# A change to a kernel

A Trainium2 kernel in raw Bass. Each change is traced through the code before it is run; then its result is given, and at the end why.

## The inputs

From the reference program:

~~~python
D_MODEL = 1024
BATCH = 1
SEQ = 256
DEPTH = 2
CTX_LEN = 256
GRID_W = 64
MLA_HEADS = 8
QK_NOPE_DIM = 64
QK_ROPE_DIM = 32
QK_HEAD_DIM = QK_NOPE_DIM + QK_ROPE_DIM
V_HEAD_DIM = 64
Q_LORA_RANK = 256
KV_LORA_RANK = 128
MLA_OUT = MLA_HEADS * V_HEAD_DIM
CONV_DIM = 512
CONV_K = 3
IN_SPLITS = [Q_LORA_RANK,
             Q_LORA_RANK + KV_LORA_RANK,
             Q_LORA_RANK + KV_LORA_RANK + QK_ROPE_DIM,
             Q_LORA_RANK + KV_LORA_RANK + QK_ROPE_DIM + CONV_DIM,
             Q_LORA_RANK + KV_LORA_RANK + QK_ROPE_DIM + 2 * CONV_DIM]
D_IN = Q_LORA_RANK + KV_LORA_RANK + QK_ROPE_DIM + 3 * CONV_DIM
KV_COL_START = Q_LORA_RANK
KV_COL_END = Q_LORA_RANK + KV_LORA_RANK + QK_ROPE_DIM
MIX_WIDTH = MLA_OUT + CONV_DIM
D_FF = 2816
N_MOD = 9
ROPE_BASE = 10000.0
EPS = 1e-6
Q_BLOCK = 128
ATTN_SCALE = 1.0 / math.sqrt(QK_HEAD_DIM)
DEPTH_2 = 1
D_MIX = D_MODEL
ML_HEADS = 4
ML_HEAD_DIM = 128
ML_WIDTH = ML_HEADS * ML_HEAD_DIM
HG_HEADS = 4
CONV_W = 3
def setup_inputs(seed=0):
    out = dict(first_inputs(seed))
    for name, value in second_inputs(seed + 1).items():
        if name != "x":
            out[name + "_2"] = value
    return out
def setup_inputs(seed=0):
    import zlib
    import numpy as np
    out = dict(_drawn_inputs(seed))
    spreads = {}
    factors = {'ctx': 3.245,
     'b_ada': 3.037,
     'q_norm_w': 8.0,
     'kv_norm_w': 8.0,
     'norm1_w_2': 2.976,
     'mlstm_norm_w_2': 14.704,
     'hgrn_lb_logits_2': 8.0,
     'hgrn_norm_w_2': 3.113,
     'norm2_w_2': 6.541}
    for name, (base, spread) in spreads.items():
        noise = np.random.default_rng([zlib.crc32(name.encode()), seed]).standard_normal(out[name].shape)
        drawn = base * np.exp(spread * noise) if base else spread * noise
        out[name] = __import__('jax').numpy.asarray(drawn.astype(out[name].dtype))
    for name, factor in factors.items():
        out[name] = (out[name] * factor).astype(out[name].dtype)
    return out
~~~

## The kernel

This version passes the check below. Parts that the changes do not touch are left out, as marked.

~~~python
from contextlib import ExitStack
import numpy as np
import concourse.bass as bass
from concourse import mybir
F32 = mybir.dt.float32
F32R = mybir.dt.float32r
U32 = mybir.dt.uint32
ACT = mybir.ActivationFunctionType
ALU = mybir.AluOpType
AX_X = mybir.AxisListType.X
P = 128
D = 1024
# ... lines 13 to 36 left out
    at, where = 0, {}
# ... lines 38 to 70 left out
COND_STEP = 9
def _column_steps():
    steps = {}
    for name, first in (("10", 3), ("20", 2), ("11", 2)):
        for p in range(first, UP):
            steps[f"up{name}", p] = 1 if p == 2 else 2
# ... lines 77 to 80 left out
    steps["up11", COND_STEP - 2], steps["up11", COND_STEP - 1], steps["up11", COND_STEP] = 1, 0, 0
# ... lines 82 to 85 left out
def _order():
    order = []
    for i in range(DEPTH):
        for n in (1, 2):
            name = f"{n}{i}"
            order += [(f"up{name}", p) for p in range(UP)]
# ... lines 92 to 95 left out
    order += [("up", j) for j in range(UP)] + [("down", j) for j in range(4 * len(GROUPS))]
    return order
ORDER = _order()
AT = {unit: at for at, unit in enumerate(ORDER)}
N_UNITS = len(ORDER)
def _columns_behind():
    behind, n = {}, 0
    for unit in ORDER:
        of, j = unit
        counts = [COLUMN_STEPS.get((of, j), 0)] if of.startswith("up") else \
# ... lines 106 to 108 left out
    assert n == len(COLUMNS) and COLUMNS[sum(len(behind[at]) for at in range(AT["up11", COND_STEP]))] == ("mod", 0)
# ... lines 110 to 120 left out
def build_program(nc, stream, sides_in, columns_in, cond_in, x_in, ctx2_in, params_in, consts_in, out, until=None):
    with ExitStack() as stack:
# ... lines 123 to 146 left out
        with ExitStack() as shared:
            h_hi = shared.enter_context(nc.sbuf_tensor("h_hi", [P, KC, T], F32R))
            h_lo = shared.enter_context(nc.sbuf_tensor("h_lo", [P, KC, T], F32R))
            hidden_hi = shared.enter_context(nc.sbuf_tensor("hidden_hi", [P, FC, T], F32R))
            hidden_lo = shared.enter_context(nc.sbuf_tensor("hidden_lo", [P, FC, T], F32R))
        h = sb("h", [P, 2 * KC, T])
        arena = sb("arena", [P, 2 * FC, T])
        bank = [stack.enter_context(nc.psum_tensor(f"bank{b}", [P, 512], F32)) for b in range(8)]
        sems = {}
        def sem(name):
            if name not in sems:
                sems[name] = stack.enter_context(nc.semaphore(name))
            return sems[name]
        def param(name, a=0, n=None):
            first, width = PARAMS[name]
            return params[:, first + a:first + a + (width - a if n is None else n)]
        def const(name, a=0, n=None, rows=P):
            first, width = CONSTS[name]
            held, first = (consts, first) if first < EARLY_CONSTS else (late, first - EARLY_CONSTS)
            return held[0:rows, first + a:first + a + (width - a if n is None else n)]
        ident, ones = const("ident"), const("ones")
        unit_full = [sem(f"unit_full{s}") for s in range(RING)]
        side_full = [sem(f"side_full{j}") for j in range(SCALE_UNITS)]
        X_PARTS = 4
        x_full = [sem(f"x_full{j}") for j in range(X_PARTS)]
        side_raw = [arena[:, a:a + 4, :].rearrange("p a t -> p (a t)") for a in (0, 4, 8, 22, 26, 30)]
        side_raw += [column_slots[:, :, :].rearrange("p s d -> p (s d)"), late[:, 0:KC * UNIT]]
        side_raw = [a.rearrange("p (k n) -> p k n", k=KC) for a in side_raw]
        column_full = [sem(f"column_full{s}") for s in range(COLUMN_RING)]
        column_done = sem("column_done")
        unit_begun = sem("unit_begun")
        half_begun = sem("half_begun")
        half_high = sem("half_high")
        half_ready = sem("half_ready")
        loaded = sem("inputs_loaded")
        x_updated = sem("x_updated")
        UPDATES = [f"{s}{i}" for i in range(DEPTH) for s in ("ffn1", "mix", "ffn2")]
        BANKED = UPDATES + ["mix_b", "ffn_b"]
        NORMS = [(f"norm{n + 1}{i}", 3 * i + n, CTX if i == DEPTH - 1 and n == 2 else 0)
                 for i in range(DEPTH) for n in range(3)]
        NORMS += [("final1", 3 * DEPTH, CTX), ("norm_a", 3 * DEPTH + 1, CTX), ("norm_b", 3 * DEPTH + 2, CTX),
                  ("final2", 3 * DEPTH + 3, CTX)]
        NORM_AT = {name: n for n, (name, _, _) in enumerate(NORMS)}
        UPDATED = {name: updates for name, updates, _ in NORMS}
        START = {name: t0 for name, _, t0 in NORMS}
        OUT_BANK = (2, 3, 6, 7, 0, 1, 2, 3)
        PAIR_BANKS = ((0, 1), (2, 3), (6, 7))
        ROW_BANK, TURN_BANK = 4, 5
        TURNED_BANK = (6, 7, 0, 1)
        SUM_BANK, SPREAD_BANK = 4, 5
        norm_rms, norm_rinv = small[:, 64:68], small[:, 68:72]
        ADDED = KC - 2
        square_sum = rinv
        norm_diag = rms
        def earlier(name, counts):
            return sum(1 for n, (other, _, t0) in enumerate(NORMS) if n < NORM_AT[name] and counts(other, t0))
# ... lines 203 to 208 stand in the diff
        def adds_before(name):
            return sum(adds(other) for other, _, _ in NORMS[:NORM_AT[name]])
        def sum_bank(name):
            return bank[6 if name == "norm10" else SUM_BANK]
        def raw_parts(name, kc=KC):
            return (1 if START[name] else 2) * kc + sum((1 if START[other] else 2) * KC for other in DELAYED[:DELAYED.index(name)])
        def halves(name):
            return ((1, 0, CTX), (0, CTX, T)) if START[name] == 0 else ((0, CTX, T),)
        THEN = {"norm20": ("in0", 0), "norm30": ("up20", 0), "norm11": ("up11", 0), "norm21": ("in1", 0), "norm31": ("up21", 0)}
        TAIL = FC - KC
        areas = [((lambda kc: h_hi[:, kc, :]), (lambda kc: h_lo[:, kc, :])),
                 ((lambda kc: hidden_hi[:, TAIL + kc, :]), (lambda kc: hidden_lo[:, TAIL + kc, :]))]
        OPERAND_AREA = {"norm10": 1, "norm20": 0, "norm30": 0, "norm11": 1, "norm21": 0, "norm31": 0, "norm_a": 0, "norm_b": 0}
        RAW_AREA = {"norm10": 0, "norm20": 1, "norm30": 1, "norm11": 0, "norm21": 1, "norm31": 1}
        SPILLS = {"10": True, "20": False, "11": True, "21": False, "": False}
        def hidden_parts(name, p):
            if SPILLS[name] and p >= TAIL:
                return h_hi[:, p - TAIL, :], h_lo[:, p - TAIL, :]
            return hidden_hi[:, p, :], hidden_lo[:, p, :]
        RAW_UNITS, FIRST_RAW = 2, 3
        unit_bias = small[:, 84:84 + 4 * FIRST_RAW].rearrange("p (s c) -> p s c", s=2)
        delayed_bias = [[[unit_bias[:, sub, 2 * u + which:2 * u + which + 1] for which in range(2)] for sub in range(2)]
                        for u in range(FIRST_RAW)]
        def raw_units(name):
            return 0 if name not in DELAYED else FIRST_RAW if name == "norm10" else RAW_UNITS
        BIAS_BANK = 5
        norm_scale = rms
        sum_weights = small[:, 96:112].rearrange("p (k w) -> p k w", w=2)
        eps_squared = small[:, 112:113]
        JOINED_BANK, FACTOR_BANK, FINAL_BANK = 5, 4, 7
        def h_before(name):
            return KC * earlier(name, modulated)
        def joint(name):
            return name[:5] in ("norm1", "norm2", "norm3") or name in ("norm_a", "norm_b")
        def sums_done(name):
            return sum(1 for other, _, _ in NORMS[:NORM_AT[name]] if other not in ("final1", "norm_a"))
        def diags_before(name):
            return sum((T - t0) // P for other, _, t0 in NORMS[:NORM_AT[name]] if other not in DELAYED)
        def before_updates(update):
            return KC * (UPDATES.index(update) if update in UPDATES else 3 * DEPTH + 1 + BANKED.index(update) - 3 * DEPTH)
        IN_BANK = (0, 1, 2, 3) + (6, 7, 2, 3) * 3
        ROPE_BANK = (4, 0)
        def full_wait(engine, at):
            engine.wait_ge(unit_full[at % RING], 16 * (at // RING + 1))
        FFNS = ["10", "20", "11", "21"]
        class Chain:
            def __init__(self, engine, name):
                self.engine, self.sem, self.n = engine, sem(name), 0
            def mark(self, instruction):
                self.n += 1
                instruction.then_inc(self.sem, 1)
                return self.n
            def wait(self, n):
                self.engine.wait_ge(self.sem, n)
            def link(self, instruction):
                self.wait(self.mark(instruction))
# ... lines 265 to 364 left out
        def _(sp):
# ... lines 366 to 369 left out
            for n in range(n_units):
# ... lines 371 to 383 left out
                if n == AT["up11", COND_STEP]:
# ... lines 385 to 405 left out
        def _(pe):
# ... lines 407 to 496 left out
            def first_unit(unit, accs, at):
                hi, lo = normed(0, RAW_AREA["norm10"])
                if unit == FIRST_RAW - 1:
                    pe.wait_ge(sem("scale_moved"), 1)
                for sub in range(2):
                    pe.wait_ge(half_high, At.half + 1)
                    buffer = At.half % 2
                    for kc in range(KC):
                        if unit == sub == 0:
                            pe.wait_ge(sem("raw_ready"), raw_parts("norm10", kc + 1))
# ... lines 507 to 518 left out
                    if unit == 1 and sub == 0:
                        sum_squares("norm10")
# ... lines 521 to 524 left out
                    if unit == 1 and sub == 0:
                        spread_scale("norm10")
# ... lines 527 to 616 left out
            def swiglu(name, norm, norm_after):
                f, t0 = FFNS.index(name), START[norm]
                operand = normed(t0, OPERAND_AREA[norm])
                def pair(p):
                    j, at = p % PAIRS, AT[f"up{name}", p]
# ... lines 622 to 624 left out
                    if p < raw_units(norm) and norm == "norm10":
                        first_unit(p, accs, at)
                        return
                    if p < raw_units(norm):
                        raw_unit(norm, p, accs, t0, (None, sem("pair_ready")), at)
                        return
                    if p == raw_units(norm) and norm in DELAYED:
# ... lines 632 to 958 left out
            def conv_ffn():
                def pair(p):
                    j, at = p % PAIRS, AT["up", p]
# ... lines 962 to 995 left out
        def _(act):
# ... lines 997 to 999 left out
            def convert(at, sub, chunks=KC):
                buffer = At.half % 2
                full_wait(act, at)
                if At.half:
                    act.wait_ge(half_begun, At.half)
                nc.scalar.activation(w_hi[:, buffer, 0:chunks, :], raw[at % RING][:, 0:chunks, sub * P:(sub + 1) * P], ACT.Copy)\
                    .then_inc(half_high, 1)
                At.half += 1
# ... lines 1008 to 1058 left out
            def first_norm(first, second, third, fourth, finish_silu):
                name = "norm10"
# ... lines 1061 to 1113 left out
                for kc in range(squared, KC):
                    square(name, kc)
                act.wait_ge(sem("norm_summed"), sums_done(name) + 1)
                nc.scalar.activation(norm_rms[:, 0:(T - t0) // P], bank[SUM_BANK][:, 0:(T - t0) // P], ACT.Sqrt, bias=const("eps"),
                                     scale=1.0 / D).then_inc(sem("rms_ready"), 1)
                if then is not None:
                    convert(*then)
                if not modulated(name, t0):
                    return
                modulated_high(name)
            def modulated_high(name):
                before, hi = h_before(name), areas[OPERAND_AREA[name]][0]
                for kc in range(KC + 1):
                    if kc < KC:
                        act.wait_ge(sem("h_scaled"), before + kc + 1)
                        s, b = modulation(name, kc, 0)
                        nc.scalar.activation(gate_h[:, kc, :], gate_h[:, kc, :], ACT.Identity, bias=b, scale=s).then_inc(sem("h_lat_ready"), 1)
                    if kc > 0:
                        act.wait_ge(sem("h_lat_ready"), before + kc)
                        nc.scalar.activation(hi(kc - 1)[:, CTX:], gate_h[:, kc - 1, :], ACT.Copy).then_inc(sem("h_high"), 1)
            def joined_norm():
                chunks = (T - START["final1"]) // P
                sums = bank[JOINED_BANK][:, 0:2 * chunks].rearrange("p (c w) -> p w c", w=2)
                convert(AT["gate", 0], 0)
                for kc in range(ADDED, KC):
                    square("final1", kc)
                nc.scalar.activation(small[:, 72:73], const("eps"), ACT.Sqrt)
                act.wait_ge(sem("square_added"), adds_before("final1") + KC)
                nc.scalar.activation(norm_rms[:, 0:chunks], sums[:, 1, :], ACT.Sqrt, bias=eps_squared, scale=1.0 / D).then_inc(sem("rms_ready"), 1)
                act.sem_inc(sem("square_ready"), KC)
                nc.scalar.activation(norm_rms[:, chunks:2 * chunks], sums[:, 0, :], ACT.Sqrt, bias=const("eps"), scale=1.0 / D)\
                    .then_inc(sem("rms_ready"), 1)
                act.wait_ge(column_done, sums_before(len(COLUMNS)))
                act.dma_start(late[:, 0:N_CONSTS - EARLY_CONSTS], consts_in[:, EARLY_CONSTS:]).then_inc(sem("late_consts"), 16)
                convert(AT["in", 0], 0)
                modulated_high("norm_a")
            def swiglu(name, norm_name, norm_after):
                f, t0 = FFNS.index(name), START[norm_name]
                def silu(p, j):
                    act.wait_ge(sem("pair_ready"), p + (UP * f + 1))
                    nc.scalar.activation(squares[:, j, t0:], bank[PAIR_BANKS[j][0]][:, 0:T - t0], ACT.Silu).then_inc(sem("silu_ready"), 1)
                def delayed_silu(p=0):
                    act.wait_ge(sem("gate_scaled"), sum(raw_units(other) for other in DELAYED_FFN[:DELAYED_FFN.index(norm_name)]) + p + 1)
                    act.wait_ge(sem("bias_moved"), DELAYED.index(norm_name) + 1)
                    for which, a, b in halves(norm_name):
                        last = nc.scalar.activation(squares[:, p, a:b], squares[:, p, a:b], ACT.Silu, bias=delayed_bias[p][0][which])
                        own.mark(last) if which else None
                    own.wait(own.n)
                    last.then_inc(sem("silu_ready"), 1)
                def high(p, j):
                    act.wait_ge(sem("pair_moved"), p + (UP * f + 4))
                    nc.scalar.activation(hidden_parts(name, p)[0][:, t0:], squares[:, j, t0:], ACT.Copy).then_inc(sem("hidden_high"), 1)
                if norm_name == "norm10":
                    first_norm(*(AT[f"up{name}", p] for p in range(4)), delayed_silu)
                elif norm_name in DELAYED:
                    delayed_norm(norm_name, *(AT[f"up{name}", p] for p in range(3)))
                else:
# ... lines 1171 to 1184 stand in the diff
                        silu(p - 1, (p - 1) % PAIRS)
                    if p + 1 < UP:
                        convert(AT[f"up{name}", p + 1], 0)
                    else:
                        convert(AT[f"down{name}", 0], 0, GROUPS[0])
                    high(p - 1, (p - 1) % PAIRS)
                last = (UP - 1, (UP - 1) % PAIRS)
                down(name, norm_after, lambda: silu(*last), lambda: high(*last), then=THEN.get(norm_after))
            def down(name, norm_after, *ahead, then=None):
                for n in range(2 * 4 * len(GROUPS)):
                    if n + 1 < 2 * 4 * len(GROUPS):
                        at = AT[f"down{name}", (n + 1) // 2]
                        convert(at, (n + 1) % 2, chunks=GROUPS[(n + 1) // 2 % len(GROUPS)])
                    if n < len(ahead):
                        ahead[n]()
                    if name == "21":
                        context_norm(n)
                    if n >= 7 and (n - 7) % (2 * len(GROUPS)) < 2:
                        kc = 2 * ((n - 7) // (2 * len(GROUPS))) + (n - 7) % (2 * len(GROUPS))
                        square(norm_after, kc)
                        if norm_after in DELAYED:
                            raw_high(norm_after, kc)
                if then is not None:
                    convert(AT[then], 0)
            def out_product(name, norm_after, then=None):
                for n in range(8):
                    if n < 7 and (n or name != "out"):
                        convert(AT[name, (n + 1) // 2], (n + 1) % 2)
                    if n >= 2:
                        square(norm_after, n - 2)
                        if norm_after in DELAYED:
                            raw_high(norm_after, n - 2)
                if then is not None:
                    convert(then, 0)
            def mla_and_conv(i):
# ... lines 1220 to 1226 stand in the diff
                        first = t0 if c < 2 else 0
                        act.wait_ge(sem("latent_moved"), 4 * i + c + 1)
                        nc.scalar.activation(squares[:, c, first:], latent[:, c, first:], ACT.Square)\
                            .then_inc(sem("latent_square"), 1)
                    if 4 <= c < 12:
                        act.wait_ge(sem("conv_sum"), 12 * i + c - 3)
                        nc.scalar.activation(conv_in[:, c - 4, t0:], bank[IN_BANK[c]][:, 0:T - t0], ACT.Copy)\
                            .then_inc(sem("conv_moved"), 1)
                    if n == 9:
                        for j, width in ((0, QR), (1, KVR)):
                            first = t0 if j == 0 else 0
                            act.wait_ge(sem("latent_norm_sum"), 2 * i + j + 1)
                            nc.scalar.activation(latent_rms[:, j, first:], bank[j][:, 0:T - first], ACT.Sqrt, bias=const("eps"),
                                                 scale=1.0 / width).then_inc(sem("latent_rms"), 1)
                for n, (what, j) in enumerate(HEAD_STEPS):
                    if what == "key":
                        continue
                    act.wait_ge(sem("head_sum"), 14 * i + n + 1)
                    acc = bank[IN_BANK[8 + n % 4]]
                    if what == "rope":
                        act.wait_ge(sem("roped"), 11 * i + 2 + j)
                        for k in range(ROPE_ROWS if t0 == 0 else 0):
                            nc.scalar.activation(q_heads[NOPE:QK, ROPE_ROWS * j + k, 0:CTX], acc[ROPE * k:ROPE * (k + 1), 0:CTX],
                                                 ACT.Copy, scale=SCALE).then_inc(sem(f"query_moved{tag}"), 1)
                    elif what == "query":
                        for s in range(2):
                            nc.scalar.activation(q_heads[0:NOPE, 2 * j + s, t0:], acc[NOPE * s:NOPE * (s + 1), 0:T - t0],
                                                 ACT.Copy, scale=SCALE).then_inc(sem(f"query_moved{tag}"), 1)
                    else:
                        nc.scalar.activation(values[:, j, :], acc[:, :], ACT.Copy).then_inc(sem(f"query_moved{tag}"), 1)
                convert(AT[f"out{i}", 0], 0)
                if i == DEPTH - 1 and until is None:
                    act.wait_ge(sem("h_ready"), h_before(f"norm2{i}") + KC)
                    act.dma_start(x[:, :, 0:CTX], ctx2_in).then_inc(sem("ctx2_loaded"), 16)
                units = attention_units(t0)
                for n in range(len(units) + 2):
                    if n in CONV_STEPS[i]:
                        c = CONV_STEPS[i].index(n)
                        act.wait_ge(sem("conv_gated"), 4 * i + c + 1)
                        nc.scalar.activation(h_hi[:, 4 + c, t0:], squares[:, c, t0:], ACT.Copy).then_inc(sem("conv_high"), 1)
                    if n < len(units):
                        keys = units[n][2]
                        act.wait_ge(sem("negmax"), seen(i) + n + 1)
                        if n >= 3:
                            act.wait_ge(sem("prob_turned"), seen(i) + n - 2)
                        if n >= 4:
                            act.wait_ge(sem("sums_inverted"), seen(i) // 2 + (n - 4) // 2 + 1)
                        nc.scalar.activation(probs[:, n % 3, 0:keys], bank[SCORE_BANKS[n % 3]][:, 0:keys], ACT.Exp,
                                             bias=small[:, n % 4:n % 4 + 1],
                                             accum_out=small[:, 8 + n % 4:9 + n % 4]).then_inc(sem("exp"), 1)
                    m = n - 2
                    if m >= 0:
                        keys = units[m][2]
                        act.wait_ge(sem("prob_turned"), seen(i) + m + 1)
                        if m >= 4:
                            act.wait_ge(sem("attend_sum"), seen(i) // 2 + (m - 4) // 2 + 1)
                        nc.scalar.activation(probs_turned[:, m % 4, 0:keys], bank[6 + m % 2][:, 0:keys], ACT.Copy)\
# ... lines 1284 to 1380 left out
            def mlstm():
# ... lines 1382 to 1416 left out
                out_product("out", "norm_b", AT["up", 0])
# ... lines 1418 to 1436 left out
            def conv_ffn():
# ... lines 1438 to 1454 left out
                for p in range(UP):
                    if p:
                        convert(AT["up", p], 1)
                        move(p - 1, (p - 1) % PAIRS, p - 1 < PAIRS)
                    convert(AT["up", p + 1] if p + 1 < UP else AT["down", 0], 0)
# ... lines 1460 to 1477 left out
            if until is None:
# ... lines 1479 to 1482 left out
                norm("norm_b", ADDED, (AT["up", 0], 1))
# ... lines 1484 to 1486 left out
        def _(dve):
# ... lines 1488 to 1490 left out
            def convert(at, sub, chunks=KC):
                buffer = At.half % 2
                dve.wait_ge(half_high, At.half + 1)
                nc.vector.tensor_tensor(w_lo[:, buffer, 0:chunks, :], raw[at % RING][:, 0:chunks, sub * P:(sub + 1) * P],
                                        w_hi[:, buffer, 0:chunks, :].bitcast(F32), ALU.subtract).then_inc(half_ready, 1)
                At.half += 1
# ... lines 1497 to 1577 left out
            def first_norm(first, second, third, fourth, scale_unit, finish_unit):
                name = "norm10"
# ... lines 1580 to 1632 left out
                                                       ALU.mult, ALU.mult).then_inc(x_updated, 1)
                    return
                scaled_and_low(name, factor)
            def scaled_and_low(name, factor, then=None):
                before, (hi, lo) = h_before(name), areas[OPERAND_AREA[name]]
                for kc in range(KC + 2):
                    if kc < KC:
                        nc.vector.tensor_tensor(gate_h[:, kc, :], x[:, kc, CTX:], factor, ALU.mult).then_inc(sem("h_scaled"), 1)
                    if kc >= 2:
                        c = kc - 2
                        dve.wait_ge(sem("h_high"), before + c + 1)
                        nc.vector.tensor_tensor(lo(c)[:, CTX:], gate_h[:, c, :], hi(c)[:, CTX:].bitcast(F32), ALU.subtract)\
                            .then_inc(sem("h_ready"), 1)
                    if kc == 2 and then:
                        convert(*then)
            def joined_norm():
                n, chunks = NORM_AT["final1"], (T - START["final1"]) // P
                for part in range(2):
                    some = slice(part * chunks, (part + 1) * chunks)
                    dve.wait_ge(sem("rms_ready"), n + part + 1)
                    nc.vector.reciprocal(norm_rinv[:, some], norm_rms[:, some]).then_inc(sem("diag_ready"), chunks)
                dve.wait_ge(sem("rinv_spread"), n + 1)
                scaled_and_low("norm_a", bank[FACTOR_BANK][:, 0:LAT], (AT["in", 0], 0))
            def final_update(kc):
                dve.wait_ge(sem("rinv_spread"), NORM_AT["norm_a"] + 1)
                nc.vector.scalar_tensor_tensor(x[:, kc, CTX:], x[:, kc, CTX:], param("final1", kc, 1), bank[FINAL_BANK][:, 0:LAT],
                                               ALU.mult, ALU.mult).then_inc(x_updated, 1)
            def swiglu(name, norm_name):
                f, t0 = FFNS.index(name), START[norm_name]
                def product(p, j):
                    dve.wait_ge(sem("silu_ready"), p + (UP * f + 1))
                    nc.vector.tensor_tensor(squares[:, j, t0:], squares[:, j, t0:], bank[PAIR_BANKS[j][1]][:, 0:T - t0], ALU.mult)\
                        .then_inc(sem("pair_moved"), 1)
                def delayed_products(p=0):
                    dve.wait_ge(sem("pair_ready"), UP * f + p + 1)
                    nc.vector.tensor_tensor(squares[:, p, t0:], bank[PAIR_BANKS[p][0]][:, 0:T - t0], norm_scale[:, t0:], ALU.mult)\
                        .then_inc(sem("gate_scaled"), 1)
                    own.link(nc.vector.tensor_tensor(squares[:, 3, t0:], bank[PAIR_BANKS[p][1]][:, 0:T - t0], norm_scale[:, t0:], ALU.mult))
                def delayed_product(p=0):
                    dve.wait_ge(sem("bias_moved"), DELAYED.index(norm_name) + 1)
                    dve.wait_ge(sem("silu_ready"), UP * f + p + 1)
                    for which, a, b in halves(norm_name):
                        last = nc.vector.scalar_tensor_tensor(squares[:, p, a:b], squares[:, 3, a:b], delayed_bias[p][1][which],
                                                              squares[:, p, a:b], ALU.add, ALU.mult)
                        own.mark(last) if which else None
                    own.wait(own.n)
                    last.then_inc(sem("pair_moved"), 1)
                def rest(p, j):
                    dve.wait_ge(sem("hidden_high"), p + (UP * f + 1))
                    hi, lo = hidden_parts(name, p)
                    nc.vector.tensor_tensor(lo[:, t0:], squares[:, j, t0:], hi[:, t0:].bitcast(F32), ALU.subtract)\
                        .then_inc(sem("hidden_ready"), 1)
                if norm_name == "norm10":
                    first_norm(*(AT[f"up{name}", p] for p in range(4)), delayed_products, delayed_product)
                elif norm_name in DELAYED:
                    delayed_norm(norm_name, *(AT[f"up{name}", p] for p in range(3)))
                else:
# ... lines 1690 to 1702 stand in the diff
                    else:
                        product(p - 1, (p - 1) % PAIRS)
                    columns(f"up{name}", p, True)
                    if p + 1 < UP:
                        convert(AT[f"up{name}", p + 1], 0)
                    else:
                        convert(AT[f"down{name}", 0], 0, GROUPS[0])
                    rest(p - 1, (p - 1) % PAIRS)
                    columns(f"up{name}", p)
                last = (UP - 1, (UP - 1) % PAIRS)
                return (lambda: product(*last)), (lambda: rest(*last))
            def update_chunk(name, kc, t0):
                dve.wait_ge(sem("acc_ready"), KC * BANKED.index(name) + kc + 1)
                acc = bank[OUT_BANK[kc]]
                for start, which in ((0, 1), (CTX, 0)):
                    if start >= t0:
                        last = nc.vector.scalar_tensor_tensor(x[:, kc, start:start + CTX], acc[:, start - t0:start - t0 + CTX],
                                                              gates[:, kc, which:which + 1], x[:, kc, start:start + CTX],
                                                              ALU.mult, ALU.add)
                last.then_inc(x_updated, 1)
            def context_norm(n):
                if n == CTX_RINV:
                    factors(2, 0, ("norm_a",))
                    own.link(nc.vector.tensor_tensor(scales[:, :, 0], scales[:, :, 0], param("final1"), ALU.mult))
                    dve.wait_ge(sem("ctx_rms"), 1)
                    own.link(nc.vector.reciprocal(ctx_rinv, ctx_rms))
                if 0 <= n - CTX_SCALED < KC:
                    kc = n - CTX_SCALED
                    nc.vector.tensor_tensor(ctx_h[kc], x[:, kc, 0:CTX], ctx_rinv, ALU.mult).then_inc(sem("ctx_scaled"), 1)
                if 0 <= n - CTX_LOW < KC:
                    kc = n - CTX_LOW
                    dve.wait_ge(sem("ctx_high"), kc + 1)
                    nc.vector.tensor_tensor(h_lo[:, kc, 0:CTX], ctx_h[kc], h_hi[:, kc, 0:CTX].bitcast(F32), ALU.subtract)\
                        .then_inc(sem("ctx_ready"), 1)
            def down(name, update, t0, which, j_gate, factor, norm_after, ahead=()):
                delayed = norm_after in DELAYED
                for n in range(2 * 4 * len(GROUPS)):
                    if name == "" and n + 1 == LOW_AHEAD:
                        dve.wait_ge(half_ready, At.half)
                    if name == "" and n + 1 < LOW_AHEAD:
                        pass
                    elif n + 1 < 2 * 4 * len(GROUPS):
                        convert(AT[f"down{name}", (n + 1) // 2], (n + 1) % 2, chunks=GROUPS[(n + 1) // 2 % len(GROUPS)])
                    elif delayed:
                        convert(AT[THEN[norm_after]], 0)
                    if n < len(ahead):
                        ahead[n]()
                    if name == "21":
                        context_norm(n)
                    if n == 3:
                        gate_factors(which, j_gate, factor)
                        if norm_after == "final1":
                            own.mark(nc.vector.memset(sum_weights[:, :, 0], 1.0))
                            own.mark(nc.vector.memset(eps_squared, EPS * EPS))
                            own.link(nc.vector.tensor_tensor(sum_weights[:, :, 1], param("final1"), param("final1"), ALU.mult))
                            own.link(nc.vector.tensor_scalar(sum_weights[:, :, 1], sum_weights[:, :, 1], EPS, None, ALU.add))
                            dve.sem_inc(sem("sum_weights"), 1)
# ... lines 1760 to 1783 left out
                        convert(AT[THEN[norm_after]], 0)
                    if n:
                        update_chunk(update, n - 1, t0)
                    if n >= 2 and delayed:
                        raw_low(norm_after, n - 2)
                update_chunk(update, 7, t0)
                if delayed:
                    for kc in (KC - 2, KC - 1):
                        raw_low(norm_after, kc)
                        add_square(norm_after, kc)
            def mla_and_conv(i):
                tag, t0 = f"mix{i}", CTX if i == DEPTH - 1 else 0
                def delayed_latents(u=0):
                    dve.wait_ge(sem("latent_sum"), 4 * i + 2 * u + 2)
                    for sub in range(2):
                        c, first = 2 * u + sub, t0 if u == 0 else 0
                        target = latent[:, c, :] if c < 3 else q_heads[:, HEADS, :]
                        own.link(nc.vector.tensor_tensor(target[:, first:], bank[c][:, 0:T - first], norm_scale[:, first:], ALU.mult))
                        dve.wait_ge(sem("bias_moved"), DELAYED.index(f"norm2{i}") + 1)
                        for which, a, b in (((1, 0, CTX),) if first == 0 else ()) + ((0, CTX, T),):
                            last = nc.vector.tensor_scalar(target[:, a:b], target[:, a:b], delayed_bias[u][sub][which], None, ALU.add)
                            own.mark(last) if which else None
                        own.wait(own.n)
                        last.then_inc(sem("latent_moved"), 1)
                def latent_norm(j):
                    first = t0 if j == 0 else 0
                    dve.wait_ge(sem("latent_rms"), 2 * i + j + 1)
                    own.link(nc.vector.reciprocal(latent_rinv[:, j, first:], latent_rms[:, j, first:]))
                    for c, w in ((0, param(f"q_norm{i}", 0, 1)), (1, param(f"q_norm{i}", 1, 1))) if j == 0 else \
                            ((2, param(f"kv_norm{i}")),):
                        nc.vector.scalar_tensor_tensor(latent[:, c, first:], latent[:, c, first:], w, latent_rinv[:, j, first:],
                                                       ALU.mult, ALU.mult).then_inc(sem("latent_ready"), 1)
                def rope(r):
                    dve.wait_ge(sem("exchanged"), 2 * i + r + 1)
                    if r == 0:
                        R = slice(NOPE, QK)
                        f, turned = q_heads[R, HEADS, CTX:], rope_tmp[R, 0:LAT]
                        own.mark(nc.vector.tensor_tensor(turned, bank[ROPE_BANK[0]][R, 0:LAT], const("sin")[R], ALU.mult))
                        own.link(nc.vector.tensor_tensor(f, f, const("cos")[R], ALU.mult))
                        nc.vector.tensor_tensor(f, f, turned, ALU.add).then_inc(sem("roped"), 1)
                        dve.wait_ge(sem("roped"), 11 * i + 1)
                        return
                    for hd in range(HEADS):
                        m, row = divmod(hd, ROPE_ROWS)
                        nc.vector.tensor_scalar(q_heads[NOPE:QK, hd, CTX:], bank[ROPE_BANK[1]][ROPE * row:ROPE * (row + 1), m * LAT:(m + 1) * LAT],
                                                SCALE, None, ALU.mult).then_inc(sem("roped"), 1)
                def rope_products(j):
                    acc = bank[IN_BANK[8 + j % 4]][:, CTX - t0:T - t0]
                    dve.wait_ge(sem("head_sum"), 14 * i + j + 1)
                    own.mark(nc.vector.tensor_tensor(rope_parts[0][:, j * LAT:(j + 1) * LAT], acc, const("cos"), ALU.mult))
                    last = nc.vector.tensor_tensor(rope_parts[1][:, j * LAT:(j + 1) * LAT], acc, const("sin"), ALU.mult)
                    own.wait(own.n)
                    last.then_inc(sem("roped"), 1)
                def conv_product(c):
                    dve.wait_ge(sem("conv_sum"), 12 * i + 9 + c)
                    dve.wait_ge(sem("conv_moved"), 8 * i + 5 + c)
                    nc.vector.tensor_tensor(conv_in[:, 4 + c, t0:], conv_in[:, 4 + c, t0:], bank[IN_BANK[12 + c]][:, 0:T - t0], ALU.mult)\
# ... lines 1841 to 1849 stand in the diff
                        rope(0)
                    if n in (10, 12):
                        latent_norm((n - 10) // 2)
                    if n >= 13:
                        conv_product(n - 13)
                for n, (what, j) in enumerate(HEAD_STEPS):
                    if what == "rope":
                        rope_products(j)
                    if what == "key":
                        dve.wait_ge(sem("head_sum"), 14 * i + n + 1)
                        for s in range(2):
                            nc.vector.tensor_copy(k_heads[0:NOPE, 2 * j + s, :], bank[IN_BANK[8 + n % 4]][NOPE * s:NOPE * (s + 1), :])\
                                .then_inc(sem("key_moved"), 1)
                        if j == 1:
                            rope(1)
                convert(AT[f"out{i}", 0], 0)
                units = attention_units(t0)
                for n in range(len(units) + 5):
                    if n < len(units):
                        keys = units[n][2]
                        dve.wait_ge(sem("score"), seen(i) + n + 1)
                        nc.vector.tensor_reduce(small[:, n % 4:n % 4 + 1], bank[SCORE_BANKS[n % 3]][:, 0:keys],
                                                axis=AX_X, op=ALU.max, negate=True).then_inc(sem("negmax"), 1)
                    m = n - 2
                    if 0 <= m < len(units) and m % 2:
                        dve.wait_ge(sem("exp"), seen(i) + m + 1)
                        if m >= 5:
                            dve.wait_ge(sem("attend_sum"), seen(i) // 2 + (m - 5) // 2 + 1)
                        nc.vector.reciprocal(small[:, 16 + (m - 1) % 4:18 + (m - 1) % 4], small[:, 8 + (m - 1) % 4:10 + (m - 1) % 4])\
                            .then_inc(sem("sums_inverted"), 1)
                    m = n - 5
                    if 0 <= m < len(units) and m % 2:
                        hd, tc, _ = units[m]
                        dve.wait_ge(sem("attend_sum"), seen(i) // 2 + m // 2 + 1)
                        numerator, inverse = (bank[m // 2 % 2][:, k * P:(k + 1) * P] for k in range(2))
                        spread_, out_ = (attended_parts[:, m // 2 % 2, k, :] for k in range(2))
                        own.link(nc.vector.tensor_copy(spread_, inverse))
                        own.link(nc.vector.tensor_tensor(out_, numerator, spread_, ALU.mult))
                        high = h_hi[:, hd // 2, tc * P:(tc + 1) * P]
                        own.link(nc.vector.tensor_copy(high, out_))
                        nc.vector.tensor_tensor(h_lo[:, hd // 2, tc * P:(tc + 1) * P], out_, high.bitcast(F32),
                                                ALU.subtract).then_inc(sem("attended"), 1)
                    if n in CONV_STEPS[i]:
                        c = CONV_STEPS[i].index(n)
                        dve.wait_ge(sem("conv_high"), 4 * i + c + 1)
                        nc.vector.tensor_tensor(h_lo[:, 4 + c, t0:], squares[:, c, t0:], h_hi[:, 4 + c, t0:].bitcast(F32), ALU.subtract)\
                            .then_inc(sem("conv_out"), 1)
            def bounds_of_decay():
                logits = param("lb").rearrange("p (d l c) -> p d l c", d=2, l=2)
                nc.vector.tensor_tensor(small[:, 56:64].rearrange("p (d c) -> p d c", d=2), logits[:, :, 0, :], logits[:, :, 1, :],
                                        ALU.subtract).then_inc(sem("bound_logits"), 1)
            def segments(a, backwards):
                v = a.rearrange("p (s t) -> p s t", s=2)
                return v[:, :, ::-1] if backwards else v
            def gate_rows(part):
                g, log_f, forward, backward = squares[:, 3, :], gate_tmp[0], gate_tmp[1], gate_tmp[2]
                sums = [forward[0:MH, :], backward[0:MH, :]]
# ... lines 1907 to 2209 left out
        def _(pool):
# ... lines 2211 to 2220 left out
            add_squares("norm10")
# ... lines 2222 to 2252 left out
            if until is None:
                add_squares("norm_b")
                for n in range(2 * UP + LOW_AHEAD):
                    at, half = AT["up", n // 2] if n < 2 * UP else AT["down", n // 2 - UP], HALVES_BEFORE_UP + n
# ... lines 2257 to 2321 left out
def lay_stream(a):
# ... lines 2323 to 2328 left out
    def up(name, w):
# ... lines 2330 to 2336 left out
    for i in range(DEPTH):
        for n in (1, 2):
            up(f"up{n}{i}", a[f"w_ffn{n}_in"][i])
# ... lines 2340 to 2360 left out
    up("up", a["w_up_2"][0])
# ... lines 2362 to 2396 left out
~~~

## The check

Each version is built for the chip and then run in the instruction-level simulator with its race detector on. The run must end, and the outputs must be finite and agree with the reference within bounds. A version can fail by a data race, a semaphore race, a deadlock, NaN or inf, wrong values, a read of memory that it has not written, or a refusal by the build. The simulator fills memory that was never written with NaN and refuses most reads of bytes that still belong to an earlier tile.

## Change 1, to the kernel above

~~~diff
--- before.py
+++ after.py
@@ -203,6 +203,7 @@
         def modulated(name, t0):
             return not name.startswith("final")
         DELAYED = ["norm10", "norm20", "norm30", "norm11", "norm21", "norm31"]
+        SHORT_BORDERS = ("norm10", "norm31")
         DELAYED_FFN = [name for name in DELAYED if name[4] != "2"]
         def adds(name):
             return KC - 1 if name in DELAYED else {"final1": KC, "norm_a": 0}.get(name, ADDED - 1)
@@ -1171,14 +1172,17 @@
                     convert(AT[f"up{name}", 1], 0)
                 for p in range(1, UP):
                     at = AT[f"up{name}", p]
+                    if p == raw_units(norm_name) - 1 and norm_name in SHORT_BORDERS:
+                        convert(AT[f"up{name}", p + 1], 1)
                     if p < raw_units(norm_name):
                         if p > 1 or norm_name != "norm10":
                             delayed_silu(p - 1)
                         high(p - 1, p - 1)
                         continue
-                    if (name, p) in (("10", 3), ("11", COND_STEP)):
+                    if p > raw_units(norm_name) or norm_name not in SHORT_BORDERS:
+                        convert(at, 1)
+                    if (name, p) in (("10", 4), ("11", COND_STEP)):
                         cond_silu(int(name == "11"))
-                    convert(at, 1)
                     if p == raw_units(norm_name):
                         delayed_silu(p - 1)
                     else:
@@ -1220,7 +1224,9 @@
                 tag, t0 = f"mix{i}", CTX if i == DEPTH - 1 else 0
                 delayed_norm(f"norm2{i}", *(AT[f"in{i}", j] for j in range(3)))
                 for n in range(16):
-                    if 3 < n < 15:
+                    if n == (0 if t0 else 4):
+                        convert(AT[f"in{i}", 2], 1)
+                    if 4 < n < 15:
                         convert(AT[f"in{i}", (n + 1) // 2], (n + 1) % 2)
                     c = n - 1
                     if 0 <= c < 3:
@@ -1690,13 +1696,16 @@
                     convert(AT[f"up{name}", 1], 0)
                 for p in range(1, UP):
                     at = AT[f"up{name}", p]
+                    if p == raw_units(norm_name) - 1 and norm_name in SHORT_BORDERS:
+                        convert(AT[f"up{name}", p + 1], 1)
                     if p < raw_units(norm_name):
                         if p > 1 or norm_name != "norm10":
                             delayed_products(p - 1)
                             delayed_product(p - 1)
                         rest(p - 1, p - 1)
                         continue
-                    convert(at, 1)
+                    if p > raw_units(norm_name) or norm_name not in SHORT_BORDERS:
+                        convert(at, 1)
                     if p == raw_units(norm_name):
                         delayed_products(p - 1)
                         delayed_product(p - 1)
@@ -1841,9 +1850,11 @@
                         .then_inc(sem("conv_u"), 1)
                 delayed_norm(f"norm2{i}", *(AT[f"in{i}", j] for j in range(3)))
                 for n in range(17):
+                    if n == (2 if t0 else 4):
+                        convert(AT[f"in{i}", 2], 1)
                     if n in (2, 3):
                         delayed_latents(n - 2)
-                    if 3 < n < 15:
+                    if 4 < n < 15:
                         convert(AT[f"in{i}", (n + 1) // 2], (n + 1) % 2)
                     columns(f"in{i}", n)
                     if n == 9:
~~~

### Trace

1. The diff, hunk by hunk.
- Names: `SHORT_BORDERS = ("norm10", "norm31")`, a Python tuple with no storage.
- ACT `swiglu`: for those two norms the second half of unit `raw_units` is converted one trip earlier (`w_hi`, `raw`, `half_begun`, `half_high`). `cond_silu(0)` goes from p = 3 to p = 4, and both `cond_silu` calls now follow `convert(at, 1)`.
- ACT `mla_and_conv`: `convert(in2, 1)` goes to n = 0 for i = 1 and stays at n = 4 for i = 0.
- DVE `swiglu`: the matching early `convert` (`w_lo`, `half_ready`).
- DVE `mla_and_conv`: `convert(in2, 1)` goes to n = 2 for i = 1, before `delayed_latents(0)`.

2. Do ACT and DVE still convert halves in the same order? In up10, the old loop began at (3,1) with p = 3, so `first_norm` leaves (3,0) converted as half 6. New: p = 2 converts (3,1), half 7; p = 3 skips `convert(at, 1)` and converts (4,0), half 8; p = 4 converts (4,1), half 9. DVE has the same conditions and the same sequence. The last trip p = 21 converts (21,1), then down 0 sub 0, as before. In up21, `raw_units` is 2: p = 1 converts (2,1), p = 2 converts (3,0), p = 3 converts (3,1). No half is skipped or repeated.

3. Same question for `in1`. The old n = 4 gave unit (4+1)//2 = 2, sub 1. New: that half is converted once at n = 0 (ACT) or n = 2 (DVE), and `4 < n < 15` starts with unit 3, sub 0. For i = 0 the equality n = 4 gives the old position. The sequences agree.

4. Can an early write hit a weight buffer still in use? Half 7 uses buffer 1, last used by half 5. ACT still runs `act.wait_ge(half_begun, At.half)` with 7, the same handshake as every other half. DVE waits `half_high` for 8 before writing `w_lo`, so it sits behind ACT's wait. Operands, shapes and engines are unchanged, and `full_wait(act, at)` still guards `raw`. No new unordered access appears.

5. Can the early (3,1) in up10 block? ACT at p = 2 waits for PE to begin half 6, that is (3,0). Pair 3 uses `PAIR_BANKS[0]` = banks 0 and 1, last used by pair 0, whose product is handed to `first_norm` as `scale_unit`/`finish_unit`, before the loop. `high(0, 0)` at p = 1 has already waited for `pair_moved`. Pair 1 sits in banks 2 and 3, so its still pending `delayed_products(1)` does not hold banks 0 and 1. The exact PE wait at p == `raw_units` is left out; on the printed lines nothing later on ACT or DVE is needed.

6. The same for up21 and `in1`. In up21, pair 2 uses banks 6 and 7, while raw pairs 0 and 1 use banks 0 to 3. In `in1`, half (2,0) is c = 4 with `IN_BANK[4]` = 6, while the latents hold banks 0 to 3; the first reuse of bank 2 is c = 6. So PE can begin (2,0) before `delayed_latents`, provided h is ready, and `delayed_norm` precedes the loop on both engines. The body of `delayed_norm` is left out. Nothing printed closes a cycle here.

7. The move of `cond_silu(0)`. Which consumer needs it? Column work is scheduled by `for name, first in (("10", 3), ...)` with `steps[f"up{name}", p] = 1 if p == 2 else 2`, so up10 gets two columns at p = 3, 4 and so on. The old call `cond_silu` at ("10", 3) sits on that same first step. For the second conditioning, `steps["up11", COND_STEP]` is 0 and the assert puts `("mod", 0)` next in line at `COND_STEP`, so the first `mod` columns come after `cond_silu(1)`. This ties columns to the conditioning vector that `cond_silu` makes. The body of `columns` and any overrides in lines 77 to 80 and 82 to 85 are left out.

8. Run p = 3 of up10 with this dependency. DVE: `delayed_products(2)`, `delayed_product(2)`, then `columns(f"up{name}", p, True)`, then `convert(AT["up10", 4], 0)`, then `rest(2)`, then `columns(f"up{name}", p)`. Two columns across two calls suggests one in the early call. That early call needs `cond_silu(0)` and stands before DVE's half 8.

9. ACT on the same trip: `delayed_silu(2)`, then convert (4,0) as half 8, waiting `half_begun` 8, which PE gives by beginning (3,1); that half is converted on both engines. Then `high(2)`, whose `pair_moved` DVE has already given. At p = 4, `convert(at, 1)` is half 9 and waits `half_begun` 9: PE must begin half 8, that is (4,0). Only after that comes `cond_silu(0)`.

10. Can PE begin half 8? Its `w_lo` products need DVE's `half_ready` to reach 9; whether PE begins half 8 before that wait is left out. DVE makes that increment in `convert(4, 0)`, behind the early `columns` call. If PE can begin half 8 only after DVE's, the cycle is: DVE columns at p = 3 wait for `cond_silu(0)`; ACT's `cond_silu(0)` is queued behind its half 9; half 9 waits for PE to begin half 8; PE waits for DVE's half 8; DVE is held at columns. The Trainium skill (PSUM page) states that ScalarE and VectorE queues are strict FIFO, so neither engine can pass the blocked wait.

11. Would the old order have had this cycle? `cond_silu(0)` stood at the head of p = 3 on ACT, before `convert(3, 1)`, so it needed nothing from DVE's p = 3 columns. The cycle is new. If the early call did nothing at p = 3, only the second `columns` call would wait; DVE's half 8 would then already be done, PE could begin it, and ACT would reach `cond_silu(0)`.

12. `cond_silu(1)` at p = 9 of up11. It now follows `convert(9, 1)`, which needs PE to begin (9,0), converted by DVE at p = 8. Steps 8 and 9 have zero columns, so DVE does not wait on the new conditioning before p = 10. No cycle here.

13. Weighing. The convert sequences, buffer guards and banks close on the printed lines. The move of `cond_silu(0)` behind half 9 may be a place where a needed signal lies behind a wait that its consumer must release. It rests on PE not beginning half 8 before DVE's half 8, which is left out, and on the early `columns` call at p = 3 doing a column and waiting for `cond_silu`, which the step table supports and the left-out body does not confirm. If both hold, the stop is certain on every schedule. The forecast is a deadlock in up10 at p = 3 on DVE and p = 4 on ACT, with a substantial chance of passing if the early call is empty there.

Verdict before the run: it deadlocks (chance of passing: 45 in 100).

### Result

The version passed the check.

## Why change 1 passed

A near version deadlocked:

~~~text
DeadlockException: Deadlock detected!
simulate(): machine quiescent with 44 timeline(s) still parked — deadlock:
  core 0 I-15487: parked on SemWait { wait: SyncWait { sync_type: semaphore, id: 146, ant_name: Some("latent_moved"), wait_mode: sem_ge_imm, wait_value: Some(5), wait_reg: None }, receive_overhead_ns: 8 }
  core 0 I-19722: parked on SemWait { wait: SyncWait { sync_type: semaphore, id: 116, ant_name: Some("half_high"), wait_mode: sem_ge_imm, wait_value: Some(234), wait_reg: None }, receive_overhead_ns: 7 }
[cut]
~~~

From that version to this one:

~~~diff
--- before.py
+++ after.py
@@ -1225,5 +1225,5 @@
                 delayed_norm(f"norm2{i}", *(AT[f"in{i}", j] for j in range(3)))
                 for n in range(16):
-                    if n == (2 if t0 else 4):
+                    if n == (0 if t0 else 4):
                         convert(AT[f"in{i}", 2], 1)
                     if 4 < n < 15:
~~~

The tightest place is `in1`, where `t0` is `CTX`. DVE at n = 2 first runs `convert(AT[f"in{i}", 2], 1)`, which waits on `half_high`, and only then `delayed_latents(0)`, which raises `latent_moved`. ACT at n = 1 (c = 0) waits for `latent_moved` at 4·1 + 0 + 1 = 5. ACT's half must therefore come before that wait, and `if n == (0 if t0 else 4):` puts it there.

The near version had 2 in place of 0. ACT would reach its convert only after the n = 1 wait, DVE would wait for that convert, and the latents stood behind DVE's wait. The message prints both sides: `latent_moved` at 5 and `half_high` at 234. It does not name the engines; ACT and DVE are likely, from the code. The rule comes from the code, with the in-order ACT and DVE queues that the Trainium skill's PSUM page states.

ACT's early half also waits on `half_begun`, so PE must begin (2,0) first. That unit's bank is `IN_BANK[4]` = 6, clear of the latents in banks 0 to 3, and the run ended. For i = 0 both engines convert at n = 4, after the latent waits and moves of n = 1 to 3, so that cycle is absent. The run was in the simulator; on a chip it is not run.

The trace in hindsight. Step 10 went wrong, and step 11's "The cycle is new" falls with it: "PE waits for DVE's half 8". Step 9's order of ACT's waits is right. That the early `columns(f"up{name}", p, True)` at p = 3 does a column and waits for `cond_silu(0)` was assumed, though the body of `columns` is left out. The printed assert ties only `("mod", 0)` to `COND_STEP` in up11; it says nothing about what the first call in up10 needs. The pass rules the cycle out; it does not tell which assumption was false.

Step 3 compared only the sequence of halves and step 6 only PE's banks. No step set ACT's `act.wait_ge(sem("latent_moved"), 4 * i + c + 1)` at n = 1 against DVE's convert ahead of `delayed_latents(n - 2)` at n = 2. Those printed lines show why ACT's half must stand before its n = 1 wait, as it does at n = 0, while 2 suffices on DVE. Step 6's "Nothing printed closes a cycle here" is true but was not earned.

To carry over. When a conversion shared by two in-order engines is moved earlier, list each engine's waits ahead of its new place and check that the producer's half precedes any wait whose signal the consumer gives only after that half.
